# A change to a kernel

A Trainium2 kernel in Tile. Each change is traced through the code before it is run; then its result is given, and at the end why.

## The inputs

From the reference program:

~~~python
D_MODEL = 1024
BATCH = 1
SEQ = 256
DEPTH = 4
N_MIXERS = 3
EPS = 1e-6
D_FF = 2816
CONV_WIDTH = 3
MLA_HEADS = 16
Q_LORA = 256
KV_LORA = 128
QK_NOPE = 64
QK_ROPE = 32
QK_HEAD = QK_NOPE + QK_ROPE
V_HEAD = 64
ROPE_THETA = 10000.0
Q_BLOCK = 128
SG_WIDTH = D_MODEL
SG_GROUPS = 8
SG_CHUNK = 128
N_A = (DEPTH + 2) // 3
N_B = (DEPTH + 1) // 3
N_C = DEPTH // 3
kernel_name = "hybrid_interleaved_macaron_trunk"
_drawn_inputs = setup_inputs
def setup_inputs(seed: int = 0) -> dict:
    key = jax.random.key(seed)
    ks = jax.random.split(key, 24)
    def nrm(k, shape, fan_in):
        return jax.random.normal(k, shape, jnp.float32) * fan_in ** -0.5
    def gain(k, shape):
        return 1.0 + 0.05 * jax.random.normal(k, shape, jnp.float32)
    x = jax.random.normal(ks[0], (BATCH, SEQ, D_MODEL), jnp.float32)
    start = jax.random.randint(ks[1], (BATCH,), 0, 4096, dtype=jnp.int32)
    positions = (start[:, None] + jnp.arange(SEQ, dtype=jnp.int32)[None, :]).astype(jnp.int32)
    return {
        "x": x,
        "positions": positions,
        "norm_g": gain(ks[2], (DEPTH, 3, D_MODEL)),
        "ffn_gate": nrm(ks[3], (DEPTH, 2, D_MODEL, D_FF), D_MODEL),
        "ffn_up": nrm(ks[4], (DEPTH, 2, D_MODEL, D_FF), D_MODEL),
        "ffn_down": nrm(ks[5], (DEPTH, 2, D_FF, D_MODEL), D_FF),
        "conv_w_in": nrm(ks[6], (N_A, D_MODEL, 3 * D_MODEL), D_MODEL),
        "conv_k": nrm(ks[7], (N_A, CONV_WIDTH, D_MODEL), CONV_WIDTH),
        "conv_w_out": nrm(ks[8], (N_A, D_MODEL, D_MODEL), D_MODEL),
        "mla_w_a": nrm(ks[9], (N_B, D_MODEL, Q_LORA + KV_LORA + QK_ROPE), D_MODEL),
        "mla_q_norm": gain(ks[10], (N_B, Q_LORA)),
        "mla_w_uq": nrm(ks[11], (N_B, Q_LORA, MLA_HEADS * QK_HEAD), Q_LORA),
        "mla_kv_norm": gain(ks[12], (N_B, KV_LORA)),
        "mla_w_ukv": nrm(ks[13], (N_B, KV_LORA, MLA_HEADS * (QK_NOPE + V_HEAD)), KV_LORA),
        "mla_q_gain": gain(ks[14], (N_B, QK_HEAD)),
        "mla_k_gain": gain(ks[15], (N_B, QK_HEAD)),
        "mla_w_o": nrm(ks[16], (N_B, MLA_HEADS * V_HEAD, D_MODEL), MLA_HEADS * V_HEAD),
        "sg_w_in": nrm(ks[17], (N_C, D_MODEL, 2 * SG_WIDTH), D_MODEL),
        "sg_v_norm": gain(ks[18], (N_C, SG_WIDTH)),
        "sg_w_s": nrm(ks[19], (N_C, SG_GROUPS, SG_CHUNK, SG_CHUNK), SG_CHUNK),
        "sg_b": 1.0 + 0.1 * jax.random.normal(ks[20], (N_C, SG_GROUPS, SG_CHUNK), jnp.float32),
        "sg_w_out": nrm(ks[21], (N_C, SG_WIDTH, D_MODEL), SG_WIDTH),
    }
def setup_inputs(seed=0):
    import zlib
    import numpy as np
    out = dict(_drawn_inputs(seed))
    spreads = {}
    factors = {'mla_q_norm': 6.496,
     'mla_kv_norm': 4.813,
     'mla_q_gain': 6.925,
     'mla_k_gain': 6.985,
     'sg_v_norm': 12.716,
     'sg_b': 4.614}
    for name, (base, spread) in spreads.items():
        noise = np.random.default_rng([zlib.crc32(name.encode()), seed]).standard_normal(out[name].shape)
        drawn = base * np.exp(spread * noise) if base else spread * noise
        out[name] = __import__('jax').numpy.asarray(drawn.astype(out[name].dtype))
    for name, factor in factors.items():
        out[name] = (out[name] * factor).astype(out[name].dtype)
    return out
~~~

## The kernel

This version passes the check below. Parts that the changes do not touch are left out, as marked.

~~~python
import math
from collections import deque
from contextlib import ExitStack
from fractions import Fraction
import numpy as np
import concourse.bass as bass
import concourse.tile as tile
from concourse import bass_utils, mybir
from concourse._compat import with_exitstack
from concourse.masks import make_identity
F32 = mybir.dt.float32
F32R = mybir.dt.float32r
BF16 = mybir.dt.bfloat16
I32 = mybir.dt.int32
AF = mybir.ActivationFunctionType
ALU = mybir.AluOpType
AX = mybir.AxisListType
PSUM = bass.MemoryType.PSUM
DRAM = bass.MemoryType.DRAM
ET = mybir.EngineType
P = 128
D = 1024
SEQ = 256
NT = SEQ // P
NK = D // P
DFF = 2816
EPS = 1e-6
DEPTH = 4
HEADS = 16
QL, KVL = 256, 128
NOPE, ROPE, VH = 64, 32, 64
QH = NOPE + ROPE
GROUPS = 8
MASKED = -(2.0 ** 100)
UNIT = 1024
N_UNITS = 9
N_RAW = 6
N_SLOTS = 29
N_BIG = 4
N_DRAM = 5
AHEAD = 4
CHAIN_AHEAD = 3
LAG = 4
CLOSE_AT, CLOSE_LAG = 10, 1
H_READ, H_TAKE, SEVENS_READ = 7, 2, 5
SEVENS, RATE, SETUP_RATE = (3, 4), 1.5, 0.8
SEVENS_TAIL = 10
DOWN_TAIL, OUT_TAIL = 12, 4
X_TURN, X_WRITE, X_READ, X_TAKE = 2, 1, 3, 12
IDLE_FIRST, IDLE_DMA, IDLE_PE, IDLE_MLA = 1, 2, 2, 4
K_POOL, K_SUM, K_SCALE, K_TURN, Q_ROPE, Q_TURN, Q_SUM, Q_WAIT = 2, 2, 3, 2, 1, 3, 3, 3
Q_POOL, R_POOL = 2, 0
S_TURN, PV, O_TURN, O_WAIT = (5, 4), 2, 2, (3, 3)
T0_PACE = 2
C_TURN, C_WAIT = 2, 0
U_WAIT = (4, 0)
WARM = (4, 6)
MANUAL = {ET.PE, ET.Activation, ET.DVE, ET.Pool, ET.SP}
FF_CHUNKS = [(c, min(512, DFF - c)) for c in range(0, DFF, 512)]
class Blank:
    def __getattr__(self, _):
        return self
    def __call__(self, *_, **__):
        return self
    def __getitem__(self, _):
        return self
class Weights:
    def __init__(self, nc, raw_pool, pool, matrices, order):
        self.nc, self.raw_pool, self.pool, self.matrices = nc, raw_pool, pool, matrices
        self.rehearsed = order is None
        self.order = order or []
        self.index = {key: n for n, key in enumerate(self.order)}
        self.made = []
        self.half_made = []
        self.loaded = []
        self.held = 0
        self.wanted = 0
    def load(self, upto):
        while len(self.loaded) < min(upto, len(self.order)):
            m, k, n, c0, width, _ = self.order[len(self.loaded)]
            view = self.matrices[m[0]][m[1:]].rearrange("(kt p) n -> p kt n", p=P)[:, k : k + n, c0 : c0 + width]
            raw = self.raw_pool.tile([P, n, width], F32, tag="raw", name=f"raw{len(self.loaded)}")
            self.nc.sync.dma_start(out=raw, in_=view)
            self.loaded.append(raw)
    def make(self):
        u = len(self.made)
        if u == len(self.order):
            return
        _, _, n, _, width, _ = self.order[u]
        self.load(u + 1)
        hi = self.pool.tile([P, n, width], F32R, tag="whi", name=f"whi{u}")
        lo = self.pool.tile([P, n, width], F32R, tag="wlo", name=f"wlo{u}")
        for part in self.parts(u, n):
            self.nc.scalar.activation(hi[:, part], self.loaded[u][:, part], AF.Copy)
        self.made.append((hi, lo, n))
        self.half_made.append((hi, lo, self.loaded[u], u + 1 + N_RAW, self.parts(u, n)))
    def parts(self, u, n):
        return [slice(k, k + 1) for k in range(n)] if u < 2 else [slice(0, n)]
    def complete(self):
        for hi, lo, src, upto, parts in self.half_made:
            for part in parts:
                self.nc.vector.tensor_tensor(out=lo[:, part], in0=src[:, part], in1=hi[:, part].bitcast(F32), op=ALU.subtract)
            self.wanted = max(self.wanted, upto)
        self.half_made.clear()
        self.hold(0)
    def hold(self, by):
        self.held += by
        if not self.held:
            self.load(self.wanted)
    def get(self, key, ahead):
        if self.rehearsed:
            if key not in self.index:
                self.index[key] = len(self.order)
                self.order.append(key)
            return Blank(), Blank(), key[2]
        u = self.index[key]
        for _ in range(2):
            if len(self.made) < min(len(self.order), u + ahead):
                self.make()
        return self.made[u]
@with_exitstack
def trunk(ctx: ExitStack, tc: tile.TileContext, x, positions, norm_g, ffn_gate, ffn_up, ffn_down,
          conv_w_in, conv_k, conv_w_out, mla_w_a, mla_q_norm, mla_w_uq, mla_kv_norm, mla_w_ukv,
          mla_q_gain, mla_k_gain, mla_w_o, sg_w_in, sg_v_norm, sg_w_s, sg_b, sg_w_out, out):
    const = ctx.enter_context(tc.tile_pool(name="const", bufs=1))
    raw_pool = ctx.enter_context(tc.tile_pool(name="raw", bufs=N_RAW))
    sevens_pool = ctx.enter_context(tc.tile_pool(name="sevens", bufs=1))
    w_pool = ctx.enter_context(tc.tile_pool(name="w", bufs=N_UNITS))
    slots = ctx.enter_context(tc.tile_pool(name="slots", bufs=N_SLOTS))
    bigs = ctx.enter_context(tc.tile_pool(name="bigs", bufs=N_BIG))
    small = ctx.enter_context(tc.tile_pool(name="small", bufs=8))
    dram = ctx.enter_context(tc.tile_pool(name="dram", bufs=N_DRAM, space=DRAM))
    banks = ctx.enter_context(tc.tile_pool(name="banks", bufs=8, space=PSUM))
    pools = const, raw_pool, sevens_pool, w_pool, slots, bigs, small, dram, banks
    ins = (x, positions, norm_g, ffn_gate, ffn_up, ffn_down, conv_w_in, conv_k, conv_w_out, mla_w_a, mla_q_norm, mla_w_uq,
           mla_kv_norm, mla_w_ukv, mla_q_gain, mla_k_gain, mla_w_o, sg_w_in, sg_v_norm, sg_w_s, sg_b, sg_w_out, out)
    order = program(Blank(), [Blank()] * len(pools), None, *ins)
    with tc.manual_schedule(engines=MANUAL):
        program(tc.nc, pools, order, *ins)
def program(nc, pools, order, x, positions, norm_g, ffn_gate, ffn_up, ffn_down,
            conv_w_in, conv_k, conv_w_out, mla_w_a, mla_q_norm, mla_w_uq, mla_kv_norm, mla_w_ukv,
            mla_q_gain, mla_k_gain, mla_w_o, sg_w_in, sg_v_norm, sg_w_s, sg_b, sg_w_out, out):
    const, raw_pool, sevens_pool, w_pool, slots, bigs, small, dram, banks = pools
    ids = [0]
    def name(tag):
        ids[0] += 1
        return f"{tag}_{ids[0]}"
    def slot(shape, dtype=F32):
        return slots.tile(shape, dtype, tag="s", name=name("s"))
    def big(shape):
        return bigs.tile(shape, F32, tag="big", name=name("big"))
    def acc():
        return banks.tile([P, 512], F32, tag="bank", name=name("acc"))
    def trp():
        return banks.tile([P, 4, P], F32, tag="bank", name=name("tr"))
    def tiny(n, tag, bufs=4):
        return small.tile([P, n], F32, tag=tag, name=name(tag), bufs=bufs)
    def fixed(shape, tag, dtype=F32):
        return const.tile(shape, dtype, tag=tag, name=tag)
    turn = [0]
    put_off = []
    def later(turns, fn):
        ids[0] += 1
        put_off.append((turn[0] + turns, ids[0], fn))
    def run_due():
        due = sorted(p for p in put_off if p[0] <= turn[0])
        for p in due:
            put_off.remove(p)
        for p in due:
            p[2]()
    matrices = {
        "gate": ffn_gate, "up": ffn_up, "down": ffn_down, "conv_in": conv_w_in, "conv_out": conv_w_out, "w_a": mla_w_a,
        "w_ukv": mla_w_ukv, "w_uq": mla_w_uq, "w_o": mla_w_o, "sg_in": sg_w_in, "sg_out": sg_w_out}
    W = Weights(nc, raw_pool, w_pool, matrices, order)
    in_chain = [False] * NT
# ... lines 176 to 180 left out
    def unit(t, m, k, n, c0, width):
        copy = 0
        if own[t]:
            own[t] -= 1
            copy = 1
        return W.get((m, k, n, c0, width, copy), AHEAD if not any(in_chain) else CHAIN_AHEAD)
    xs = [fixed([P, D], f"x{t}") for t in range(NT)]
    ident = fixed([P, P], "ident")
    ident_r = fixed([P, P], "ident_r", F32R)
    neg_half = fixed([P, 4], "neg_half")
    half = fixed([P, 1], "half")
    causal_r = fixed([P, P], "causal_r", F32R)
    n_rows = [DEPTH * 3 * NK, 2 * 3 * NK + GROUPS + QL // P + KVL // P + 2]
    C_CONV, C_SGB, C_QN, C_KVN, C_QG, C_KG = 0, 48, 56, 58, 59, 60
    columns = [fixed([P, n], f"columns{i}") for i, n in enumerate(n_rows)]
    rows = [slot([P, P]) for _ in range(2)]
    def make_columns(n):
        tr = trp()
        nc.tensor.transpose(tr[:, 0, : n_rows[n]], rows[n][: n_rows[n]], ident[: n_rows[n], : n_rows[n]])
        nc.vector.tensor_copy(out=columns[n], in_=tr[:, 0, : n_rows[n]])
    def column(at, n=1):
        return columns[1][:, at : at + n]
    def start():
        nc.sync.dma_start(out=xs[0][:, : D // 2], in_=x[0, :P, : D // 2])
        nc.scalar.dma_start(out=rows[0][: n_rows[0]], in_=norm_g.rearrange("i j (k p) -> (i j k) p", p=P))
        nc.sync.dma_start(out=xs[0][:, D // 2 :], in_=x[0, :P, D // 2 :])
        W.load(2)
        for t in range(1, NT):
            nc.sync.dma_start(out=xs[t], in_=x[0, t * P : (t + 1) * P, :])
        if order is not None:
            make_identity(nc, ident)
        nc.gpsimd.memset(neg_half, -0.5)
        nc.gpsimd.memset(half, 0.5)
        nc.vector.tensor_copy(out=ident_r, in_=ident)
        warm = acc()
        scrap = tiny(1, "scrap", 1)
        def warm_up(n):
            for _ in range(n):
                nc.tensor.matmul(warm, lhsT=ident_r, rhs=ident_r.unsqueeze(1).broadcast_to([P, 4, P]), start=True, stop=True)
        warm_up(WARM[0])
        later(3, lambda: warm_up(WARM[1]))
        later(4, lambda: nc.vector.tensor_copy(out=scrap, in_=warm[:, :1]))
        make_columns(0)
        for n in range(2, 5):
            later(n, W.make)
        nc.gpsimd.memset(rows[1], 0.0)
        at = 0
        for src in (conv_k.rearrange("a w (k p) -> (a w k) p", p=P), sg_b[0], mla_q_norm.rearrange("o (k p) -> (o k) p", p=P),
                    mla_kv_norm, mla_q_gain, mla_k_gain):
            nc.gpsimd.dma_start(out=rows[1][at : at + src.shape[0], : src.shape[1]], in_=src)
            at += src.shape[0]
        later(40, lambda: make_columns(1))
        causal = slot([P, P])
        nc.gpsimd.memset(causal, 0.0)
        nc.gpsimd.affine_select(out=causal, in_=causal, compare_op=ALU.is_ge, fill=MASKED, base=0,
                                pattern=[[-1, P]], channel_multiplier=1)
        later(41, lambda: nc.vector.tensor_copy(out=causal_r, in_=causal))
    def split(src, shape):
        hi, lo = slot(shape, F32R), slot(shape, F32R)
        nc.scalar.activation(hi, src, AF.Copy)
        nc.vector.tensor_tensor(out=lo, in0=src, in1=hi.bitcast(F32), op=ALU.subtract)
        return hi, lo
    def transposed(parts):
        tr = trp()
        for n, part in enumerate(parts):
            nc.tensor.transpose(tr[: part.shape[-1], n, :], part, ident)
        return tr
    def lhs_of(src, n):
        tr = transposed([src[:, k * P : (k + 1) * P] for k in range(n)])
        return split(tr[:, :n, :], [P, n, P])
    class Turned:
        def __init__(self, z, n):
            self.n = n
            self.d = dram.tile([4, 32, 4, n, 32], F32, tag="turn", name=name("turn"))
            later(1, lambda: nc.sync.dma_start(out=self.d.rearrange("i a j k b -> (i a) j k b"), in_=z))
        def read(self):
            self.y = (big if self.n > 4 else slot)([P, 4, self.n, 32])
            for j in range(4):
                nc.sync.dma_start(out=self.y[32 * j : 32 * j + 32], in_=self.d[:, :, j].rearrange("i a k b -> a i k b"))
        def take(self, k):
            m = min(4, self.n - k)
            hi, lo = slot([P, m, P], F32R), slot([P, m, P], F32R)
            src = self.y[:, :, k : k + m].rearrange("p i k b -> p k i b")
            nc.scalar.activation(hi.rearrange("p k (i b) -> p k i b", b=32), src, AF.Copy)
            nc.vector.tensor_tensor(out=lo.rearrange("p k (i b) -> p k i b", b=32), in0=src,
                                    in1=hi.bitcast(F32).rearrange("p k (i b) -> p k i b", b=32), op=ALU.subtract)
            return hi, lo
    def products(banks, a, k, w, wk, cols, first, last):
        ah, al, wh, wl = a[0], a[1], w[0], w[1]
        for ps, c in zip(banks, cols):
            nc.tensor.matmul(ps, lhsT=ah[:, k, :], rhs=wh[:, wk, c], start=first, stop=False)
            nc.tensor.matmul(ps, lhsT=ah[:, k, :], rhs=wl[:, wk, c], start=False, stop=False)
        for ps, c in zip(banks, cols):
            nc.tensor.matmul(ps, lhsT=al[:, k, :], rhs=wh[:, wk, c], start=False, stop=last)
    def linear(t, a, m, c0, width, n_kt, ps=None, k0=0, k1=None):
        ps = ps or acc()
        k = k0
        while k < (k1 or n_kt):
            w = unit(t, m, k, UNIT // width, c0, width)
            for j in range(w[2]):
                products([ps[:, :width]], a[(k + j) // 4], (k + j) % 4, w, j, [slice(0, width)], k + j == 0, k + j == n_kt - 1)
            k += w[2]
            if k < n_kt:
                yield
        return ps
    def linear_group(t, a, parts, width, n_kt):
        ps = [acc() for _ in parts]
        for k0 in range(0, n_kt, n_kt // 2):
            for n, (m, c0, done) in enumerate(parts):
                yield from linear(t, a, m, c0, width, n_kt, ps[n], k0, k0 + n_kt // 2)
                if k0:
                    done(ps[n])
                    yield
    def rows_into_x(t, a, m, ks, tail, factor, then):
        ps = [acc(), acc()]
        cols = [slice(0, 512), slice(512, 1024)]
        for n, k in enumerate(ks[: len(ks) - tail]):
            products(ps, a(k), k % 4, unit(t, m, k, 1, 0, D), 0, cols, n == 0, False)
            yield
        for h in range(2):
            for n in range(len(ks) - tail, len(ks), 2):
                k = ks[n]
                w = unit(t, m, k, 2, 512 * h, 512)
                for j in range(2):
                    products([ps[h]], a(k + j), (k + j) % 4, w, j, [cols[0]], n + j == 0, n + j == len(ks) - 1)
                if n < len(ks) - 2:
                    yield
            residual(t, ps[h], h, factor)
            if then is not None:
                prepare_x(t, h, min(X_TAKE, tail) if tail > OUT_TAIL and not h else X_TAKE, *then)
            else:
                (nc.sync, nc.scalar)[h].dma_start(out=out[0, t * P : (t + 1) * P, 512 * h : 512 * h + 512], in_=x_half(t, h))
            if h == 0:
                yield
        in_chain[t] = True
    def power(src, bias, scale, width, tag):
        m = tiny(width, "ms")
        nc.gpsimd.tensor_scalar(m, src, scale, bias, op0=ALU.mult, op1=ALU.add)
        r = tiny(width, tag)
        nc.gpsimd.tensor_tensor(out=r, in0=m, in1=neg_half[:, :width], op=ALU.pow)
        return r
# ... lines 322 to 324 left out
    def square_sum(src):
        ss = tiny(1, "ss", 8)
        junk = slot([P, src.shape[-1]], BF16)
        nc.scalar.activation(junk, src, AF.Square, accum_out=ss)
        return ss
    def square_x(t, h):
        sums_of_x[t][h] = square_sum(x_half(t, h))
    def factor(sums):
        total, m = tiny(1, "total"), tiny(1, "ms")
        nc.gpsimd.tensor_tensor(out=total, in0=sums[0], in1=sums[1], op=ALU.add)
        nc.gpsimd.tensor_scalar(m, total, 1.0 / D, EPS, op0=ALU.mult, op1=ALU.add)
        r, rms = tiny(1, "rstd", 8), tiny(1, "rms", 8)
        nc.gpsimd.tensor_tensor(out=r, in0=m, in1=neg_half[:, :1], op=ALU.pow)
        nc.gpsimd.tensor_tensor(out=rms, in0=m, in1=half, op=ALU.pow)
        return r, rms
    def x_half(t, h):
        return xs[t][:, h * 512 : (h + 1) * 512]
    def residual(t, ps, h, factor):
        part = x_half(t, h)
        if factor == 1.0:
            nc.vector.tensor_tensor(out=part, in0=ps, in1=part, op=ALU.add)
        else:
            nc.vector.scalar_tensor_tensor(out=part, in0=ps, scalar=factor, in1=part, op0=ALU.mult, op1=ALU.add)
    def gain_at(i, which, h):
        g0 = (i * 3 + which) * NK + 4 * h
        return columns[0][:, g0 : g0 + 4]
    def prepare_x(t, h, turns, i, which, halves_by_dma, evened):
        g = gain_at(i, which, h)
        lhs[t][h] = None
        src = x_half(t, h)
        def take(y):
            xg = slot([P, 4, P])
            for k in range(4):
                nc.scalar.activation(xg[:, k, :].rearrange("p (i b) -> p i b", b=32), y[:, :, k], AF.Copy, scale=g[:, k : k + 1])
            lhs[t][h] = split(xg, [P, 4, P]) + (xg,)
        later(1, lambda: square_x(t, h))
        if evened:
            src = slot([P, 512])
            nc.vector.tensor_scalar(src, x_half(t, h), scales[t][0], None, op0=ALU.mult)
        if halves_by_dma[h]:
            turn_half(src, take, turns)
        else:
            later(X_TURN, lambda: turn_by_pe(t, h, g, src))
    def turn_half(src, take, turns):
        z = slot([P, 4, 4, 32])
        nc.vector.transpose(z.rearrange("p j k b -> p k j b"), src.rearrange("p (k j b) -> p k j b", j=4, b=32))
        d = dram.tile([4, 32, 4, 4, 32], F32, tag="xturn", name=name("xturn"))
        y = slot([P, 4, 4, 32])
        def write():
            W.hold(1)
            nc.sync.dma_start(out=d.rearrange("i a j k b -> (i a) j k b"), in_=z)
        def read():
            for j in range(4):
                nc.sync.dma_start(out=y[32 * j : 32 * j + 32], in_=d[:, :, j].rearrange("i a k b -> a i k b"))
            W.hold(-1)
        later(X_WRITE, write)
        later(X_READ, read)
        later(turns, lambda: take(y))
    def turn_by_pe(t, h, g, src):
        tr = transposed([src[:, k * P : (k + 1) * P] for k in range(4)])
        xg = slot([P, 4, P])
        nc.vector.tensor_tensor(out=xg, in0=tr, op=ALU.mult, in1=g.unsqueeze(2).broadcast_to([P, 4, P]))
        lhs[t][h] = split(xg, [P, 4, P]) + (xg,)
    class Lhs:
        def __init__(self, t):
            self.t = t
        def __getitem__(self, h):
            assert lhs[self.t][h] is not None, (self.t, h)
            return lhs[self.t][h]
    def normed(t, idle, evened=False):
        for _ in range(idle):
            yield
        in_chain[t] = False
        r, rms = factor(sums_of_x[t])
        last, scales[t] = scales[t], (r, rms)
        if evened:
            r = tiny(1, "evened", 8)
            nc.gpsimd.tensor_tensor(out=r, in0=scales[t][0], in1=last[1], op=ALU.mult)
        return Lhs(t), r
    def ffn(t, i, j, shared, then):
        with_sevens = i + j > 0
        seven = SEVENS if with_sevens else ()
        a, r = yield from normed(t, IDLE_FIRST if i + j == 0 else (IDLE_DMA, IDLE_PE)[j], with_sevens)
        shared["r", t] = r
        if t == NT - 1 and seven:
            lanes.append(sevens(i, j, seven, shared, blocks_of[i, j]))
        gate, up, down = (("gate", i, j), ("up", i, j), ("down", i, j))
        plain = [n for n in range(len(FF_CHUNKS)) if n not in seven]
        ks = [k for n in plain + list(seven) for k in range(4 * n, 4 * n + FF_CHUNKS[n][1] // P)]
        tail = SEVENS_TAIL if seven else DOWN_TAIL
        full = len(ks) - tail
        hs = [None] * len(FF_CHUNKS)
        sg = [None] * len(FF_CHUNKS)
        z = []
        def gate_done(n, ps):
            w = FF_CHUNKS[n][1]
            sg[n] = slot([P, w])
            nc.scalar.activation(sg[n], ps[:, :w], AF.Silu, scale=r)
        def up_done(n, ps):
            w = FF_CHUNKS[n][1]
            at = plain.index(n)
            if at % 2 == 0:
                nk = sum(FF_CHUNKS[m][1] for m in plain[at : at + 2]) // P
                z[:] = [(big if nk > 4 else slot)([P, 4, nk, 32]), 0, []]
            h = slot([P, w])
            nc.vector.scalar_tensor_tensor(out=h, in0=ps[:, :w], scalar=r, in1=sg[n], op0=ALU.mult, op1=ALU.mult)
# ... lines 431 to 434 left out
            z[2].append((n, k0))
            if at % 2 == 1 or at == len(plain) - 1:
                rec = Turned(z[0], z[1])
                for m, k0 in z[2]:
# ... lines 439 to 452 left out
        def read(n):
            rec, k0 = shared["rec", t, n]
            if k0 == 0:
                rec.read()
        def take(n):
            rec, k0 = shared["rec", t, n]
            hs[n] = rec.take(k0)
        events = {}
        first = sum(FF_CHUNKS[n][1] for n in plain) // 64
        for n in range(len(FF_CHUNKS)):
            k = ks.index(4 * n)
            at = first + (k if k < full else full + (k - full) // 2)
            events.setdefault(at - (SEVENS_READ if n in seven else H_READ), []).append(lambda n=n: read(n))
            events.setdefault(at - H_TAKE, []).append(lambda n=n: take(n))
        if seven and t == 0:
            events.setdefault(CLOSE_AT, []).append(lambda: follow(CLOSE_LAG))
        for at, _ in enumerate(body()):
# ... lines 470 to 472 left out
    def follow(turns):
        t = int(turns > lag[0])
        pause[t] += abs(turns - lag[0])
        lag[0] = turns
    blocks_of = {}
    buffers = {"21": 0, "11": 1, "12": 2, "22": 3}
    def next_buffers():
        buffers.update({"11": buffers["21"], "12": buffers["11"], "22": buffers["12"], "21": buffers["22"]})
    def block_of(i, j, n, m, name_, onto=None):
        row, col = int(name_[0]) - 1, int(name_[1]) - 1
        c0 = FF_CHUNKS[n][0] + 256 * col
        view = matrices[m][i, j].rearrange("(kt p) n -> p kt n", p=P)[:, 4 * row : 4 * row + 4, c0 : c0 + 256]
        if onto is not None:
            nc.gpsimd.dma_start(out=onto, in_=view, accum_op=ALU.add)
            return onto
        raw = sevens_pool.tile([P, 4, 256], F32, tag=f"block{buffers[name_]}", name=name("block"))
        nc.gpsimd.dma_start(out=raw, in_=view)
        return raw
    def load_first(i, j, every):
        raws = blocks_of[i, j] = {}
        for n, block in enumerate(("21", "11", "12", "22")):
            def load(block=block):
                raws[block] = block_of(i, j, SEVENS[0], "gate", block)
            later(1 + every * n, load)
    def sevens(i, j, chunks, shared, first):
        (a11, a12), (a21, a22) = lhs[0], lhs[1]
        units = [(n, m) for n in chunks for m in ("gate", "up")]
        raws = [first] + [{} for _ in units[1:]]
        def load(u, *names):
            for name_ in names:
                if u < len(units):
                    raws[u][name_] = block_of(i, j, *units[u], name_)
        forms = {}
        def combine(x, y, op):
            f = slot([P, 4, P])
            nc.vector.tensor_tensor(out=f, in0=x, in1=y, op=op)
            return f
        def high(key, src, pool, shape):
            hi, lo = (pool.tile(shape, F32R, tag=tag, name=name(tag)) for tag in ("whi", "wlo")) if pool else (slot(shape, F32R), slot(shape, F32R))
            nc.scalar.activation(hi, src, AF.Copy)
            forms[key] = hi, lo, src
        def low(key):
            hi, lo, src = forms[key]
            nc.vector.tensor_tensor(out=lo, in0=src, in1=hi.bitcast(F32), op=ALU.subtract)
        forms_of_x = {}
        def form(key, x, y, op):
            forms_of_x[key] = combine(x, y, op)
            return forms_of_x[key]
        def high_x(key):
            high(key, forms_of_x[key], None, [P, 4, P])
        right = ("11", "11", "11", "21", "12", "11", "22")
        added = (None, "12", "22", None, "22", "21", None)
        last = 7 * len(units) - 1
        def sum_of(s):
            u, q = divmod(s, 7)
            if s > last:
                return
            to = raws[u][right[q]]
            if q in (4, 5):
                block_of(i, j, *units[u], added[q], to)
            else:
                nc.vector.tensor_tensor(out=to, in0=to, in1=raws[u][added[q]], op=ALU.add)
        def high_of(s):
            if s <= last:
                high(s, raws[s // 7][right[s % 7]], w_pool, [P, 4, 256])
        s1 = form("s1", a21[2], a22[2], ALU.subtract)
        yield
        yield
        s2 = form("s2", s1, a11[2], ALU.subtract)
        high_x("s1")
        high_of(0)
        yield
        yield
        low("s1")
        form("s3", a11[2], a21[2], ALU.subtract)
        high_x("s2")
        yield
# ... lines 550 to 555 left out
        low("s2")
        form("s4", a12[2], s2, ALU.add)
        high_of(1)
        yield
# ... lines 560 to 563 left out
        outs = [None, None]
        def snapshot(ps):
            v = slot([P, 256])
            nc.scalar.activation(v, ps[:, :256], AF.Copy)
            return v
        def add(to, ps, v, op):
            nc.vector.tensor_tensor(out=to, in0=ps[:, :256], in1=v, op=op)
        r = [shared["r", t] for t in range(NT)]
        def gate_halves(y, z, u2, vs):
            def first():
                nc.scalar.activation(vs[1][:, :256], y[:, :256], AF.Silu, scale=r[1])
            def second():
                add(vs[0][:, 256:], z, u2, ALU.subtract)
            def third():
                nc.scalar.activation(vs[1][:, 256:], vs[1][:, 256:], AF.Silu, scale=r[1])
                nc.scalar.activation(vs[0], vs[0], AF.Silu, scale=r[0])
                gates[:] = vs
            return [first, second, third]
        def up_halves(y, z, u2, vs, n, sg):
            def times_gate(t, cols, src):
                nc.vector.scalar_tensor_tensor(out=vs[t][:, cols], in0=src, scalar=r[t], in1=sg()[t][:, cols], op0=ALU.mult, op1=ALU.mult)
            def turn_over(t):
                zt = slot([P, 4, 4, 32])
                nc.vector.transpose(zt.rearrange("p j k b -> p k j b"), vs[t].rearrange("p (k j b) -> p k j b", j=4, b=32))
                shared["rec", t, n] = Turned(zt, 4), 0
            def first():
                times_gate(1, slice(0, 256), y[:, :256])
            def second():
                add(vs[0][:, 256:], z, u2, ALU.subtract)
            def third():
                times_gate(1, slice(256, 512), vs[1][:, 256:])
                turn_over(1)
            def fourth():
                times_gate(0, slice(0, 512), vs[0])
                turn_over(0)
            return [first, second, third, fourth]
        for s in range(last + 1):
            u, q = divmod(s, 7)
            if q == 1:
                v1 = snapshot(y)
            elif q == 3:
                v2 = snapshot(y)
            elif q == 4:
                vs = [slot([P, 512]) for _ in range(NT)]
                add(vs[0][:, :256], x, v1, ALU.add)
            elif q == 5:
                v3 = snapshot(y)
            if s + 1 <= last:
                low(s + 1)
            if (s + 2) % 7 in (1, 2):
                sum_of(s + 2)
            if (s + 2) % 7 == 1:
                sum_of(s + 5)
            if (s + 2) % 7 == 3:
                sum_of(s + 4)
            if q == 3:
                next_buffers()
                load(u + 1, "11")
            if q == 4:
                load(u + 1, "12", "22")
            if q == 5:
                load(u + 1, "21")
            if pending:
                pending.pop(0)()
            yield
            if q == 0:
                y = acc()
            elif q == 1:
                z = acc()
            elif q == 3:
                x = acc()
            ps = (y, z, y, x, y, y, z)[q]
            left = (a11, forms["s1"], forms.get("s2"), a12, forms.get("s3"), a22, forms.get("s4"))
            ah, al, wh, wl = left[q][0], left[q][1], forms[s][0], forms[s][1]
            for k in range(4):
                for n, (f, w) in enumerate(((ah, wh), (ah, wl), (al, wh))):
                    nc.tensor.matmul(ps[:, :256], lhsT=f[:, k, :], rhs=w[:, k, :], start=q in (0, 1, 3) and k + n == 0, stop=k == 3 and n == 2,
                                     skip_group_check=True)
            del forms[s]
            if q == 5:
                add(vs[1][:, 256:], z, v3, ALU.subtract)
            high_of(s + 2)
            if s == 0:
                low("s3")
                high_x("s4")
            if s == 1:
                low("s4")
            if q == 6:
                if u % 2 == 0:
                    pending += gate_halves(y, z, v2, vs)
                else:
                    pending += up_halves(y, z, v2, vs, chunks[u // 2], lambda: gates)
            yield
        while pending:
            pending.pop(0)()
            yield
        follow(LAG)
    def conv(t, i, ia, shared, then):
        a, r = yield from normed(t, IDLE_DMA)
        ms = [None] * 2
        def convolved(j, z):
            zp = transposed([z[:, k * P : (k + 1) * P] for k in range(4)])
            zT = slot([P, 4, P + 2])
            if t == 0:
                nc.vector.memset(zT[:, :, 0:2], 0.0)
            else:
                nc.vector.tensor_copy(out=zT[:, :, 0:2], in_=shared["z", t - 1, j][:, :, P : P + 2])
            nc.scalar.activation(zT[:, :, 2 : P + 2], zp, AF.Copy)
            shared["z", t, j] = zT
            cv = slot([P, 4, P])
            for k in range(4):
                taps = [column(C_CONV + (3 * ia + w) * NK + 4 * j + k) for w in range(3)]
                nc.vector.tensor_scalar(cv[:, k, :], zT[:, k, 0:P], taps[0], None, op0=ALU.mult)
                for w in (1, 2):
                    nc.vector.scalar_tensor_tensor(out=cv[:, k, :], in0=zT[:, k, w : w + P], scalar=taps[w],
                                                   in1=cv[:, k, :], op0=ALU.mult, op1=ALU.add)
            shared["cv", t, j] = cv
        def gated(j, bs):
            bT = transposed([bs[:, k * P : (k + 1) * P] for k in range(4)])
            m = slot([P, 4, P])
            nc.vector.tensor_tensor(out=m, in0=bT, in1=shared["cv", t, j], op=ALU.mult)
            ms[j] = split(m, [P, 4, P])
        cs = [None] * 2
        def c_done(j, ps):
            cs[j] = slot([P, 512])
            nc.scalar.activation(cs[j], ps, AF.Copy, scale=r)
        def h_done(j, ps):
            z = slot([P, 512])
            nc.vector.scalar_tensor_tensor(out=z, in0=ps, scalar=r, in1=cs[j], op0=ALU.mult, op1=ALU.mult)
            later(4, lambda: convolved(j, z))
        def b_done(j, ps):
            bs = slot([P, 512])
            nc.scalar.activation(bs, ps, AF.Copy, scale=r)
            later(3, lambda: gated(j, bs))
        w_in = ("conv_in", ia)
        parts = ((c_done, D), (h_done, 2 * D), (b_done, 0))
        yield from linear_group(t, a, [(w_in, c, lambda ps, f=f: f(0, ps)) for f, c in parts], 512, NK)
        if t == 0:
            load_first(i, 1, 6)
        for f, c in parts:
            f(1, (yield from linear(t, a, w_in, c + 512, 512, NK)))
            yield
# ... lines 706 to 708 left out
    def prepare_spatial(ic):
        def load():
            for j in range(2):
                g = slot([P, 512])
                nc.gpsimd.dma_start(out=g, in_=sg_v_norm[ic, 512 * j : 512 * j + 512].partition_broadcast(P))
                sg_gain.append(g)
                ws = slot([P, 4, P])
                nc.gpsimd.dma_start(out=ws, in_=sg_w_s[ic, 4 * j : 4 * j + 4].rearrange("g t s -> t g s"))
                later(10 + j, lambda j=j, ws=ws: mask(j, ws))
        def mask(j, ws):
            wm = slot([P, 4, P])
            nc.gpsimd.affine_select(out=wm, in_=ws, compare_op=ALU.is_ge, fill=0.0, base=0,
                                    pattern=[[0, 4], [-1, P]], channel_multiplier=1)
            later(6, lambda: turn_over(j, wm))
        def turn_over(j, wm):
            tr = transposed([wm[:, k, :] for k in range(4)])
            sg_wT[j] = slot([P, 4, P])
            nc.scalar.activation(sg_wT[j], tr, AF.Copy)
        later(70, load)
    def spatial(t, i, ic, _, then):
        a, r = yield from normed(t, IDLE_DMA)
        vs, sums = [], []
        def v_done(v):
            vv = slot([P, 512])
            nc.scalar.activation(vv, v, AF.Gelu_apprx_tanh, scale=r)
            vs.append(vv)
            sums.append(square_sum(vv))
            if len(vs) == 2:
                rv.append(factor(sums)[0])
                for j in range(2):
                    later(3 + j, lambda j=j: normal(j))
# ... lines 740 to 742 left out
        def normal(j):
            vn = slot([P, 512])
            nc.vector.scalar_tensor_tensor(out=vn, in0=vs[j], scalar=rv[0], in1=sg_gain[j], op0=ALU.mult, op1=ALU.mult)
            later(2, lambda: mix(j, vn))
        def mix(j, vn):
            mp = acc()
            for k in range(4):
                nc.tensor.matmul(mp[:, k * P : (k + 1) * P], lhsT=sg_wT[j][:, k, :], rhs=vn[:, k * P : (k + 1) * P],
                                 start=True, stop=True)
            mx = slot([P, 4, P])
            nc.vector.tensor_tensor(out=mx, in0=mp.rearrange("p (k n) -> p k n", n=P), op=ALU.add,
                                    in1=column(C_SGB + 4 * j, 4).unsqueeze(2).broadcast_to([P, 4, P]))
            mixed[j] = mx
        def gated(j, m):
            ms[j] = lhs_of(m, 4)
        us = [None] * 2
        def u_done(j, ps):
            us[j] = slot([P, 512])
            nc.scalar.activation(us[j], ps, AF.Gelu_apprx_tanh, scale=r)
            later(U_WAIT[j], lambda: u_mixed(j))
        def u_mixed(j):
            m = slot([P, 512])
            nc.vector.tensor_tensor(out=m, in0=us[j], in1=mixed[j].rearrange("p k n -> p (k n)"), op=ALU.mult)
            later(2, lambda: gated(j, m))
# ... lines 767 to 775 left out
    def prepare_rope():
        eng = nc.gpsimd
        H = ROPE // 2
        inv_freq = const.tile([P, H], F32, tag="inv_freq", name="inv_freq")
# ... lines 780 to 782 left out
        pos_i = const.tile([P, NT], I32, tag="pos_i", name="pos_i")
        nc.gpsimd.dma_start(out=pos_i, in_=positions[0].rearrange("(t p) -> p t", p=P), allow_slow_non_contiguous=True)
        pos = const.tile([P, NT], F32, tag="pos", name="pos")
        eng.tensor_copy(out=pos, in_=pos_i)
        n_el = NT * H
        def t_():
            return small.tile([P, n_el], F32, tag="rope", name=name("rope"), bufs=12)
# ... lines 790 to 792 left out
        MAGIC = 1.5 * 2.0 ** 23
        def rounded(src, scale):
            y = t_()
            eng.tensor_scalar(y, src, scale, MAGIC, op0=ALU.mult, op1=ALU.add)
            z = t_()
            eng.tensor_scalar(z, y, MAGIC, None, op0=ALU.subtract)
            return z
        def fma(a, c, b):
            y = t_()
            eng.tensor_scalar(y, a, float(c), None, op0=ALU.mult)
            z = t_()
            eng.tensor_tensor(out=z, in0=y, in1=b, op=ALU.add)
            return z
# ... lines 806 to 811 left out
        PI_F = Fraction("3.14159265358979323846264338327950288419716939937510582097494459")
# ... lines 813 to 836 left out
        LIM = 3.1415925
        def wrapped(src, offset):
            y = t_()
            eng.tensor_scalar(y, src, offset, 1.0, op0=ALU.add, op1=ALU.mult)
            k = rounded(y, 1.0 / two_pi)
            y = fma(k, -float(p1), y)
            y = fma(k, -float(p2), y)
            z = t_()
            eng.tensor_scalar(z, y, LIM, -LIM, op0=ALU.min, op1=ALU.max)
            return z
        return wrapped(th, 0.0), wrapped(th, math.pi / 2)
    def prepare_mla(ib):
        H = ROPE // 2
        got = {}
        def angles():
            nc.gpsimd.tensor_tensor(out=qk_gain, in0=column(C_QG + ib), in1=column(C_KG + ib), op=ALU.mult)
            nc.gpsimd.memset(qk_gain[NOPE:QH], 1.0)
            for n, src in (("q", mla_q_gain), ("k", mla_k_gain)):
                got[n] = fixed([P, ROPE], n + "_pe")
                nc.gpsimd.dma_start(out=got[n], in_=src[ib, NOPE:].partition_broadcast(P))
            got["angles"] = prepare_rope()
        def circular():
            for n, src in zip(("sin", "cos"), got["angles"]):
                got[n] = fixed([P, NT, H], n)
                nc.scalar.activation(got[n].rearrange("p t h -> p (t h)"), src, AF.Sin)
        def fill():
            halves = (slice(0, H), slice(H, ROPE))
            for n in "qk":
                cc, ss = tables[n]
                for t in range(NT):
                    for h in range(2):
                        nc.gpsimd.tensor_tensor(out=cc[:, t, halves[h]], in0=got["cos"][:, t, :], in1=got[n][:, halves[h]], op=ALU.mult)
                        nc.gpsimd.tensor_tensor(out=ss[:, t, halves[h]], in0=got["sin"][:, t, :], in1=got[n][:, halves[1 - h]], op=ALU.mult)
                    nc.gpsimd.tensor_scalar(ss[:, t, :H], ss[:, t, :H], -1.0, None, op0=ALU.mult)
# ... lines 871 to 873 left out
    def rope_into(dst, src, table, t, n):
        H = ROPE // 2
        cc, ss = table
        u, v = (small.tile([P, n, ROPE], F32, tag=f"ro{n}", name=name("ro"), bufs=4) for _ in range(2))
        eng = (nc.vector, nc.gpsimd)[R_POOL]
        eng.tensor_tensor(out=u[:, :, :H], in0=src[:, :, H:], in1=ss[:, t, :H].unsqueeze(1).broadcast_to([P, n, H]), op=ALU.mult)
        eng.tensor_tensor(out=u[:, :, H:], in0=src[:, :, :H], in1=ss[:, t, H:].unsqueeze(1).broadcast_to([P, n, H]), op=ALU.mult)
        nc.vector.tensor_tensor(out=v, in0=src, in1=cc[:, t, :].unsqueeze(1).broadcast_to([P, n, ROPE]), op=ALU.mult)
        nc.vector.tensor_tensor(out=dst, in0=v, in1=u, op=ALU.add)
    def mla(t, i, ib, shared, then):
# ... lines 884 to 889 left out
        for _ in range(C_TURN):
# ... lines 891 to 904 left out
        for _ in range(1 + C_WAIT):
# ... lines 906 to 910 left out
        def head_squares(y, n, how):
            ss = tiny(4, "ssk")
            if how != 3:
                sq = slot([P, 4, n])
                if how == 2:
                    nc.scalar.activation(sq, y[:, :, :n], AF.Square)
                else:
                    (nc.vector, nc.gpsimd)[how].tensor_tensor(out=sq, in0=y[:, :, :n], in1=y[:, :, :n], op=ALU.mult)
                return ss, sq
# ... lines 920 to 924 left out
        def reduced(ss, sq):
            if sq is not None:
                nc.vector.tensor_reduce(out=ss, in_=sq, axis=AX.X, op=ALU.add)
            return ss
        def keys(b, w):
            ps = acc()
            products([ps], c, 0, w, 0, [slice(512 * (b % 2), 512 * (b % 2) + 512)], True, True)
            kv = slot([P, 4, NOPE + VH])
            nc.scalar.activation(kv, ps.rearrange("p (h d) -> p h d", d=NOPE + VH), AF.Copy, scale=rkv)
            kv_parts.append(kv)
            sq = head_squares(kv, NOPE, K_POOL)
            later(K_SUM, lambda: keys_sum(kv, sq))
        def keys_sum(kv, sq):
            ss = reduced(*sq)
            m = tiny(4, "msk")
            nc.gpsimd.tensor_scalar(m, ss, 1.0 / QH, base, op0=ALU.mult, op1=ALU.add)
            rk = tiny(4, "rk")
            nc.gpsimd.tensor_tensor(out=rk, in0=m, in1=neg_half, op=ALU.pow)
            later(K_SCALE, lambda: keys_scaled(kv, rk))
        def keys_scaled(kv, rk):
            kn = slot([P, 4, QH])
            nc.vector.tensor_tensor(out=kn[:, :, :NOPE], in0=kv[:, :, :NOPE],
                                    in1=rk.unsqueeze(2).broadcast_to([P, 4, NOPE]), op=ALU.mult)
            nc.vector.tensor_tensor(out=kn[:, :, NOPE:], in0=kr.unsqueeze(1).broadcast_to([P, 4, ROPE]),
                                    in1=rk.unsqueeze(2).broadcast_to([P, 4, ROPE]), op=ALU.mult)
            later(K_TURN, lambda: keys_turned(kn))
        def keys_turned(kn):
            tr = transposed([kn[:, k, :] for k in range(4)])
            y = slot([QH, 4, P])
            nc.scalar.activation(y, tr[:QH], AF.Copy)
            kT.append(y)
        def queries(b, w):
            ps = acc()
            for k in range(2):
                products([ps[:, :384]], c, 1 + k, w, k, [slice(0, 384)], k == 0, k == 1)
            q = slot([P, 4, QH])
            nc.scalar.activation(q, ps[:, :384].rearrange("p (h d) -> p h d", d=QH), AF.Copy, scale=rq)
            sq = head_squares(q, QH, Q_POOL)
            later(Q_ROPE, lambda: rope_into(q[:, :, NOPE:], q[:, :, NOPE:], tables["q"], t, 4))
            later(Q_SUM, lambda: queries_sum(b, sq))
            later(Q_TURN, lambda: queries_turned(q))
        def queries_sum(b, sq):
            ss = reduced(*sq)
            m = tiny(4, "msk")
            nc.gpsimd.tensor_scalar(m, ss, QH * EPS, None, op0=ALU.add)
            nc.gpsimd.tensor_tensor(out=fs[:, 4 * b : 4 * b + 4], in0=m, in1=neg_half, op=ALU.pow)
        def queries_turned(q):
            tr = transposed([q[:, k, :] for k in range(4)])
            y = slot([QH, 4, P])
            nc.scalar.activation(y, tr[:QH], AF.Copy, scale=qk_gain[:QH])
            qT.append(y)
        for b in range(4):
# ... lines 977 to 980 left out
        for b in range(4):
            queries(b, unit(t, ("w_uq", ib), 0, 2, 384 * b, 384))
            yield
        for _ in range(Q_WAIT):
# ... lines 985 to 1009 left out
        def values(h0, p):
            b8 = h0 // 8
            if h0 % 8 == 0:
                banks[b8] = acc()
            ops = banks[b8]
            tr = transposed([p[:, i, kb, :] for i in range(per) for kb in range(n_kb)])
            pT = slot([P, 4, P])
            nc.vector.tensor_copy(out=pT, in_=tr)
            later(PV, lambda: times_v(h0, pT, ops))
        def times_v(h0, pT, ops):
            b8 = h0 // 8
            for i in range(per):
                h = h0 + i
                for kb in range(n_kb):
                    nc.tensor.matmul(ops[:, (h % 8) * VH : (h % 8 + 1) * VH], lhsT=pT[:, i * n_kb + kb, :],
                                     rhs=shared["v", kb][h // 4][:, h % 4, NOPE:], start=(kb == 0), stop=(kb == n_kb - 1))
            if h0 % 8 + per == 8:
                rs = tiny(8, "rs")
                nc.vector.reciprocal(out=rs, in_=sums[:, 8 * b8 : 8 * b8 + 8])
                o = slot([P, 8, VH])
                nc.vector.tensor_tensor(out=o, in0=ops.rearrange("p (h d) -> p h d", d=VH),
                                        in1=rs.unsqueeze(2).broadcast_to([P, 8, VH]), op=ALU.mult)
                later(O_TURN, lambda: finish(b8, o))
        def finish(b8, o):
            os_[b8] = lhs_of(o.rearrange("p h d -> p (h d)"), 4)
        if t == 0:
            load_first(i, 1, 4)
        for h0 in range(0, HEADS, per):
            p = scores(h0)
            later(S_TURN[t], lambda h0=h0, p=p: values(h0, p))
            for _ in range(1 if t else T0_PACE):
                yield
        for _ in range(O_WAIT[t]):
            yield
        yield from rows_into_x(t, lambda k: os_[k // 4], ("w_o", ib), range(NK), OUT_TAIL, 1.0, then)
    kinds = {"ffn": (ffn, None), "conv": (conv, None), "mla": (mla, prepare_mla), "spatial": (spatial, prepare_spatial)}
    blocks = []
    counts = [0, 0, 0]
    for i in range(DEPTH):
        kind = i % 3
        blocks += [("ffn", i, 0), (("conv", "mla", "spatial")[kind], i, counts[kind]), ("ffn", i, 1)]
        counts[kind] += 1
    shareds = [{} for _ in blocks]
    def stream(t):
        for h in range(2):
            yield
            turn_by_pe(t, h, gain_at(0, 0, h), x_half(t, h))
            later(1, lambda h=h: square_x(t, h))
        for n, (kind, i, j) in enumerate(blocks):
            if t == 0 and n + 1 < len(blocks):
                prepare = kinds[blocks[n + 1][0]][1]
                if prepare:
                    prepare(blocks[n + 1][2])
            then = None
            if n + 1 < len(blocks):
                next_kind, next_i, next_j = blocks[n + 1]
                if next_kind == "ffn":
                    then = (next_i, 2 * next_j, (n % 3 == 2, True), True)
                else:
                    then = (next_i, 1, (True, next_kind != "mla"), False)
            yield from kinds[kind][0](t, i, j, shareds[n], then)
    start()
    streams = [stream(t) for t in range(NT)]
    live = [True] * NT
    def advance(t):
        W.complete()
        live[t] = next(streams[t], "end") != "end"
        turn[0] += 1
        run_due()
        if lanes:
            beside()
    def beside():
        if not all(half_ is not None for tile_ in lhs for half_ in tile_):
            return
        credit[0] += RATE if started[0] else SETUP_RATE
        while lanes and credit[0] >= 1:
            credit[0] -= 1
            if next(lanes[0], "end") == "end":
                lanes.pop()
                credit[0], started[0] = 0.0, False
    for _ in range(LAG):
# ... lines 1091 to 1097 left out
    while put_off:
        turn[0] += 1
        run_due()
    return W.order
_INS = ["x", "positions", "norm_g", "ffn_gate", "ffn_up", "ffn_down", "conv_w_in", "conv_k", "conv_w_out",
        "mla_w_a", "mla_q_norm", "mla_w_uq", "mla_kv_norm", "mla_w_ukv", "mla_q_gain", "mla_k_gain", "mla_w_o",
        "sg_w_in", "sg_v_norm", "sg_w_s", "sg_b", "sg_w_out"]
_OUT = (1, SEQ, D)
def kernel(**inputs):
# ... lines 1107 to 1109 left out
    for name in _INS:
        a = np.ascontiguousarray(inputs[name])
        arrays[f"in_{name}_dram"] = a
        args.append(nc.dram_tensor(f"in_{name}_dram", a.shape, mybir.dt.from_np(a.dtype), kind="ExternalInput").ap())
    args.append(nc.dram_tensor("out_dram", _OUT, F32, kind="ExternalOutput").ap())
# ... lines 1115 to 1119 left out
~~~

## The check

Each version is built for the chip and then run in the instruction-level simulator with its race detector on. The run must end, and the outputs must be finite and agree with the reference within bounds. A version can fail by a data race, a semaphore race, a deadlock, NaN or inf, wrong values, a read of memory that it has not written, or a refusal by the build. The simulator fills memory that was never written with NaN and refuses most reads of bytes that still belong to an earlier tile. Tile gives a tile its slot at its first write; tiles of one tag take their slots in the order in which the code first writes them, while other ready work may be reordered; a deadlock over slots is found when the kernel is built.

## Change 1, to the kernel above

~~~diff
--- before.py
+++ after.py
@@ -80,7 +80,8 @@
             m, k, n, c0, width, _ = self.order[len(self.loaded)]
             view = self.matrices[m[0]][m[1:]].rearrange("(kt p) n -> p kt n", p=P)[:, k : k + n, c0 : c0 + width]
             raw = self.raw_pool.tile([P, n, width], F32, tag="raw", name=f"raw{len(self.loaded)}")
-            self.nc.sync.dma_start(out=raw, in_=view)
+            for part in self.parts(len(self.loaded), n):
+                self.nc.sync.dma_start(out=raw[:, part], in_=view[:, part])
             self.loaded.append(raw)
     def make(self):
         u = len(self.made)
@@ -91,7 +92,10 @@
         hi = self.pool.tile([P, n, width], F32R, tag="whi", name=f"whi{u}")
         lo = self.pool.tile([P, n, width], F32R, tag="wlo", name=f"wlo{u}")
         for part in self.parts(u, n):
-            self.nc.scalar.activation(hi[:, part], self.loaded[u][:, part], AF.Copy)
+            if self.order[u][0][0] == "w_uq":
+                self.nc.vector.tensor_copy(out=hi[:, part], in_=self.loaded[u][:, part])
+            else:
+                self.nc.scalar.activation(hi[:, part], self.loaded[u][:, part], AF.Copy)
         self.made.append((hi, lo, n))
         self.half_made.append((hi, lo, self.loaded[u], u + 1 + N_RAW, self.parts(u, n)))
     def parts(self, u, n):
@@ -103,6 +107,11 @@
             self.wanted = max(self.wanted, upto)
         self.half_made.clear()
         self.hold(0)
+    def complete_first_part(self):
+        if self.half_made:
+            hi, lo, src, _, parts = self.half_made[0]
+            part = parts.pop(0)
+            self.nc.vector.tensor_tensor(out=lo[:, part], in0=src[:, part], in1=hi[:, part].bitcast(F32), op=ALU.subtract)
     def hold(self, by):
         self.held += by
         if not self.held:
@@ -203,6 +212,7 @@
     def start():
         nc.sync.dma_start(out=xs[0][:, : D // 2], in_=x[0, :P, : D // 2])
         nc.scalar.dma_start(out=rows[0][: n_rows[0]], in_=norm_g.rearrange("i j (k p) -> (i j k) p", p=P))
+        W.load(1)
         nc.sync.dma_start(out=xs[0][:, D // 2 :], in_=x[0, :P, D // 2 :])
         W.load(2)
         for t in range(1, NT):
@@ -380,10 +390,12 @@
         later(X_WRITE, write)
         later(X_READ, read)
         later(turns, lambda: take(y))
-    def turn_by_pe(t, h, g, src):
+    def turn_by_pe(t, h, g, src, between=None):
         tr = transposed([src[:, k * P : (k + 1) * P] for k in range(4)])
         xg = slot([P, 4, P])
         nc.vector.tensor_tensor(out=xg, in0=tr, op=ALU.mult, in1=g.unsqueeze(2).broadcast_to([P, 4, P]))
+        if between:
+            between()
         lhs[t][h] = split(xg, [P, 4, P]) + (xg,)
     class Lhs:
         def __init__(self, t):
@@ -1039,6 +1051,9 @@
             later(S_TURN[t], lambda h0=h0, p=p: values(h0, p))
             for _ in range(1 if t else T0_PACE):
                 yield
+    def first_unit():
+        W.make()
+        W.complete_first_part()
         for _ in range(O_WAIT[t]):
             yield
         yield from rows_into_x(t, lambda k: os_[k // 4], ("w_o", ib), range(NK), OUT_TAIL, 1.0, then)
@@ -1053,7 +1068,7 @@
     def stream(t):
         for h in range(2):
             yield
-            turn_by_pe(t, h, gain_at(0, 0, h), x_half(t, h))
+            turn_by_pe(t, h, gain_at(0, 0, h), x_half(t, h), first_unit if t + h == 0 else None)
             later(1, lambda h=h: square_x(t, h))
         for n, (kind, i, j) in enumerate(blocks):
             if t == 0 and n + 1 < len(blocks):
~~~

### Trace

1. The hunks, in diff order.
 - `load`: one DMA into `raw` becomes one per `parts` slice, on tag `raw`.
 - `make`: `hi` of a `w_uq` unit is written by VectorE instead of ScalarE, on tag `whi`.
 - `complete_first_part`: new method; it pops the first part of `half_made[0]` and writes that slice of `lo`.
 - `start`: `W.load(1)` goes before the second half of `xs[0]`.
 - `turn_by_pe`: new argument `between`, called before `split`.
 - `def first_unit()`: inserted after the scores loop of `mla`, before `for _ in range(O_WAIT[t])`.
 - `stream`: passes `first_unit` for t = 0, h = 0.

2. Does the split load cover the unit? `parts(u, n)` gives one slice per k for u < 2, else `slice(0, n)`. A unit of width 512 has n = 1024 // 512 = 2, so units 0 and 1 take slices 0:1 and 1:2, each [128, 1, 512] on both sides. Unit 2 takes 0:2 in one DMA. Every byte of `raw` is written once, and `make` reads the same slices. This closes.

3. Is the VectorE copy legal? Source F32 and destination F32R are both SBUF, 4 bytes, [128, 2, 384]. `complete` then reads `hi.bitcast(F32)` in `lo = src - hi`, the same bytes as before. Tile orders the two VectorE instructions. Legal.

4. Does `W.load(1)` disturb anything? The loop condition is `len(self.loaded) < min(upto, len(self.order))`. The first call loads unit 0, the next `W.load(2)` loads unit 1 only. Nothing is loaded twice. In the rehearsal the order is empty and the loop makes no trip.

5. What does the inserted `def` do to the text around it? Its header stands at 4 spaces, its body at 8. Of the next context lines, `for _ in range(O_WAIT[t]):` and `yield from rows_into_x(t, lambda k: os_[k // 4], ("w_o", ib), ...)` also stand at 8 spaces, and `yield`, the body of the `for`, at 12. They formerly ended `mla`; now they belong to `first_unit`. The header at 4 spaces closes the body of `mla`.

6. What happens when `between()` is called? `first_unit` holds `yield`, so it is a generator function. The call builds a generator object and discards it. `W.make()` and `W.complete_first_part()` never run, and the free names `t`, `os_`, `ib`, `then` are never looked up, so no NameError arises. The early unit is simply not made; the `later(n, W.make)` calls for n = 2, 3, 4 and `get` still make it, and `complete` handles all its parts.

7. What does `mla` now lack? It ends after the last scores trip. `rows_into_x` is gone for i = 1: no `w_o` products, no `residual` into `xs[t]`, no `prepare_x`. The rehearsal runs the same code, so `order` omits the `w_o` units consistently and no key lookup fails. The attention output would be absent from x.

8. Does the next block fail an assertion? `Lhs.__getitem__` requires `lhs[t][h] is not None`. Only `prepare_x` sets None, and it is no longer called at this point, so `lhs[t][h]` keeps the tuples made for the input of `mla`. The assertion holds. `factor(sums_of_x[t])` rereads the old sums in the same way, and `last[1]` in `normed` is the rms of `mla`. The code goes on tracing.

9. How long do those old tiles now live? Each half is `split(xg, ...) + (xg,)`: hi, lo, xg, three tiles of tag `s`. Two halves for two streams give 4 × 3 = 12 slots. `ffn(1, 1)` has i + j > 0, so it uses `sevens`, whose `(a11, a12), (a21, a22) = lhs[0], lhs[1]` reads index 2 (`combine`) as well as hi and lo. That lane is appended only when `t == NT - 1` enters `ffn`, that is, after stream 1 has issued all of its scores. So all 12 tiles have readers behind the whole of `mla` for t = 1. In the version before, `rows_into_x` made new tuples and the old ones were free after the input products of `mla`.

10. Do 12 held slots fit beside `mla`? Tag `s` has `N_SLOTS = 29`.
 - `keys` makes one `kv` per b, four per stream; `times_v` for t = 1 reads `shared["v", kb][h // 4]` for both kb: 8 slots.
 - `keys_turned` appends one `y` per b to `kT`: 4 per stream, 8 if the t = 1 scores take both key blocks, as `n_kb` in `values` asks. The body of `scores` is left out.
 - `queries_turned` appends 4 `y` to `qT` for t = 1: 4 slots.
 Together 8 + 8 + 4 = 20 around the first scores of stream 1. In the version before, 20 leaves at most 9 of 29 for the rest, which fits. Now 20 + 12 = 32, above 29 before any temporary.

11. Can reordering relieve this? The schedule is manual for PE, Activation, DVE, Pool and SP, so the queues keep written order. A `y` for stream 1 would wait for a slot; the slots held by `lhs` are released after the `sevens` reads on VectorE and PE; those stand behind the scores, transposes and copies that need the missing slot. The `kv` slots are released only after `times_v` of t = 1, also behind it. That is a cycle over slots, found when the kernel is built.

12. Are there other limits? The `raw`, `w` and PSUM users only shrink. The first blocks for `sevens` are still requested by `load_first(i, 1, 4)` in `mla`, at delays of 1, 5, 9 and 13 turns. The order of `turn_by_pe` is otherwise unchanged. Nothing earlier fails.

13. Weighing: two faults follow from the misplaced `def`. The lost `w_o` product and residual would give finite wrong values on every schedule if the kernel ran. The prolonged life of 12 `lhs` slots is met earlier, at the build: 32 slots are needed where 29 exist, with the one soft point that the reads of `kT` are in unprinted lines. The forecast is a deadlock over tag `s`, with wrong values as the fallback.

Verdict before the run: it deadlocks (chance of passing: 2 in 100).

### Result

The version deadlocked.

~~~text
DeadlockException: Deadlock detected!
Tile s_1046_6761 (needed by I-6762, InstTensorTensor from kernel.py::958) is waiting for a slot of tag 's' of pool 'slots' (bufs=29); all of that tag's slots are held by s_1011_6677, s_1018_6697, s_1025_6715, s_1033_6729, s_1035_6736, s_1042_6756, s_1044_6759, s_885_6302, s_886_6307, s_887_6308, s_893_6344, s_894_6346, s_895_6347, s_896_6362, s_897_6367, s_898_6368, s_910_6403, s_911_6405, s_912_6406, s_921_6475, s_922_6476, s_939_6522, s_948_6550, s_956_6567, s_964_6585, s_965_6586, s_984_6624, s_991_6637, s_994_6644.
Tile raw215_6809 (needed by I-6810, InstDMACopy from kernel.py::84) is waiting for a slot of tag 'raw' of pool 'raw' (bufs=6); all of that tag's slots are held by raw209_6445, raw210_6529, raw211_6531, raw212_6576, raw213_6691, raw214_6750.
If the tiles on a line above must be live at the same time, raise bufs= for their tag or give some of them another tag.
  line 1130, in kernel: with tile.TileContext(nc) as tc:
~~~

## Trying a fix

Steps 5 and 9 to 11 name the fault. Line 958 is the first `kn` write in `keys_scaled`: `s_1046_6761` finds all 29 `s` slots held, before the scores that step 10 counted. The `raw215_6809` wait at line 84 is likely secondary. Repair: return the tail to `mla`.

~~~diff
--- before.py
+++ after.py
@@ -1052,7 +1052,4 @@
             for _ in range(1 if t else T0_PACE):
                 yield
-    def first_unit():
-        W.make()
-        W.complete_first_part()
         for _ in range(O_WAIT[t]):
             yield
@@ -1066,4 +1063,7 @@
         counts[kind] += 1
     shareds = [{} for _ in blocks]
+    def first_unit():
+        W.make()
+        W.complete_first_part()
     def stream(t):
         for h in range(2):
~~~

With its tail back, `mla` replaces the `lhs` tuples and writes its residual, so the 12 old tiles no longer outlive the scores. `first_unit`, now a plain function, really runs: unit 0 is made early, one part of `lo` is written, and `complete` writes the other. The five units made by turn 4 then fit the 9 weight slots. The remaining risk is VectorE waiting for a `whi` slot on `w_uq`, but `wlo` already makes it wait likewise. A pass is likely. Chance of passing: 90 in 100.

The patched version passed the check.

The run confirms that tag `s` fits again, `first_unit` running included; the patched version was not run on a chip. The patch cures the fault by giving `mla` its own tail back. It gives up no part of the change and adds no wait, and no other printed place shows the slip. The split load, the earlier `W.load(1)` and the VectorE copy for `w_uq` were not tested alone.

## Why change 1 failed

The deciding rule is that a slot is freed only after its tile's last access, read or write; it is the builder's, whose message lists the tiles that hold the slots. Before the change, the tail of `mla` called `prepare_x` through `rows_into_x`, so new tuples took the place of the old ones. Of those, xg was then last read in `split`, and hi and lo in the input products of `mla`, whose lines are left out. The next `ffn` read fresh tiles; in the changed version its reads are of the old ones, and they are written behind the `kn` write that waits for a slot.

On a chip. The build stops while the instructions are being ordered, so no program exists and nothing reaches a chip.

The trace in hindsight. Steps 5 to 9 decided it. Step 9 says the `sevens` line "reads index 2 (`combine`) as well as hi and lo"; for `a21` `sevens` uses only index 2, as `left` holds no `a21`. Its hi and lo are likely kept by the plain products of `ffn`, whose lines are left out. Steps 10 and 11 place the stop at "the first scores of stream 1" with "A `y`" waiting; it came at `kn`, in the making of keys. If the 12 old tiles are among the holders, 17 others are, not 20. Step 10 leaned on the unprinted `scores`. The lost `w_o` residual of step 7 is real, but the failing version never ran to show it; the patched version has the residual again.

To carry over. When a `def` is inserted, check by indentation which following lines it takes from the enclosing function; if a producer of fresh tiles is lost, count the old tiles' slots up to their new last reader.
